# A change to a kernel

A Trainium2 kernel in raw Bass. Each change is traced through the code before it is run; then its result is given, and at the end why.

## The inputs

From the reference program:

~~~python
D_MODEL = 1024
BATCH = 1
SEQ = 256
DEPTH = 1
CHUNK = 64
Q_BLOCK = 128
MEM_LEN = 256
EPS = 1e-6
MLA_HEADS = 4
MLA_Q_RANK = 256
MLA_KV_RANK = 128
MLA_NOPE = 64
MLA_ROPE = 32
MLA_V = 128
ROPE_THETA = 10000.0
FOX_HEADS = 4
FOX_DIM = 64
CHK_HEADS = 4
CHK_DIM = 64
CHK_LEFT = 8
BAND = (CHK_LEFT + 1) * CHUNK
REL_MAX = 128
REL_SIZE = (CHUNK - 1) + REL_MAX + 1
A_WIDTH = MLA_HEADS * MLA_V
B_WIDTH = FOX_HEADS * FOX_DIM
C_WIDTH = CHK_HEADS * CHK_DIM
MIX_WIDTH = A_WIDTH + B_WIDTH + C_WIDTH
IN_SIZES = (MLA_Q_RANK, MLA_KV_RANK, MLA_ROPE,
            B_WIDTH, B_WIDTH, B_WIDTH, FOX_HEADS,
            C_WIDTH, C_WIDTH, C_WIDTH)
IN_WIDTH = sum(IN_SIZES)
IN_SPLIT_POINTS = tuple(int(v) for v in np.cumsum(IN_SIZES)[:-1])
CROSS_HEADS = 4
CROSS_DIM = 128
CROSS_WIDTH = CROSS_HEADS * CROSS_DIM
FFN_HIDDEN = ((-(-(8 * D_MODEL) // 3) + 255) // 256) * 256
DEPTH_2 = 2
N_EVEN = (DEPTH_2 + 1) // 2
N_ODD = DEPTH_2 // 2
GM_GROUPS = 4
GM_CH = D_MODEL // 8
def setup_inputs(seed=0):
    out = dict(first_inputs(seed))
    for name, value in second_inputs(seed + 1).items():
        if name != "x":
            out[name + "_2"] = value
    return out
def setup_inputs(seed=0):
    import zlib
    import numpy as np
    out = dict(_drawn_inputs(seed))
    spreads = {}
    factors = {'norm_cross': 8.0,
     'norm_mem': 6.01,
     'norm_mix_2': 5.898,
     'norm_ffn_2': 38.6,
     'ev_g_v_2': 41.723,
     'ev_b_s_2': 30.842,
     'ev_pool_scale_2': 22.169,
     'od_lam_q1_2': 64.0,
     'od_lam_k1_2': 64.0,
     'od_lam_q2_2': 131.375,
     'od_lam_k2_2': 7.397,
     'od_g_sub_2': 200.0,
     'final_norm_2': 22.5,
     'norm_ffn': 5.046}
    for name, (base, spread) in spreads.items():
        noise = np.random.default_rng([zlib.crc32(name.encode()), seed]).standard_normal(out[name].shape)
        drawn = base * np.exp(spread * noise) if base else spread * noise
        out[name] = jnp.asarray(drawn.astype(out[name].dtype))
    for name, factor in factors.items():
        out[name] = (out[name] * factor).astype(out[name].dtype)
    return out
~~~

## The kernel

This version passes the check below. Parts that the changes do not touch are left out, as marked.

~~~python
from contextlib import ExitStack
import numpy as np
import concourse.bass as bass
from concourse import mybir
P = 128
D = 1024
KT = D // P
T = 256
NB = T // P
EPS = 1e-6
NEG = -1e30
MLA_H, NOPE, ROPE, MLA_V = 4, 64, 32, 128
QK = NOPE + ROPE
FFN = 2816
FT = FFN // P
HEADS8, TOPK, NKEYS = 8, 16, 128
SETS = 2 * HEADS8
TILES = NKEYS
SUB = 2.0 ** -40
SUB_MAX = 2.0 ** 26
SUM_MAX = 3.4028234663852886e38 * SUB * SUB
LAM_INIT = 0.8 - 0.6 * float(np.exp(-0.3))
WINDOWS = (2, 4, 8, 16)
F32 = mybir.dt.float32
I32 = mybir.dt.int32
U32 = mybir.dt.uint32
F32R = mybir.dt.float32r
ALU = mybir.AluOpType
ACT = mybir.ActivationFunctionType
AX = mybir.AxisListType.X
SLOTS = 3
SLOT = 4096
E_SLOTS = 3
STEP = 6
CANDS = 16 + 7 * 8 + 8
# ... lines 36 to 43 stand in the diff
FILLERS = {("y", 0): 11, ("cross", 1): 8, ("ffn", 1): 8, ("mix_0", 0): 18, ("peer_0", 1): 10, ("sub", 0): 18, ("peer_1", 1): 10,
           "mix_1": 20, ("gu", 0): 6, ("probs", 0): 6, ("probs", 6): 6, ("probs", 8): 9, ("values", 4): 5, ("values", 6): 5, ("values", 15): 5}
COLS = {}
_at = 0
for _name, _n in (("norm_mix", 8), ("q_norm", 2), ("kv_norm", 1), ("out_norm", 8), ("norm_cross", 8),
                  ("norm_mem", 8), ("norm_ffn", 8), ("final_norm", 8), ("ada_b", 96),
                  ("norm_mix_2", 16), ("norm_ffn_2", 16), ("g_v", 4), ("pool_scale", 4), ("b_s", 4),
                  ("g_sub", 1), ("final_norm_2", 8), ("f_bias", 4)):
    COLS[_name] = (_at, _n)
    _at += _n
NCOLS = _at
def _plan():
    order = [("win", i) for i in range(5)] + [("mla",), ("ck",), ("cv",), ("wo", 0), ("wo", 1), ("wcq",), ("wco",)]
    order += [("gu", i) for i in range(FT // 2)] + [("down", i) for i in range(6)]
    order += [("ev", 0), ("ev", 1), ("ev", 2), ("evs",), ("evo", 0), ("evo", 1)] + [("pq", 0, i) for i in range(4)]
    order += [("od", i) for i in range(6)] + [("odo", 0), ("odo", 1)] + [("pq", 1, i) for i in range(4)]
    return order
STREAM = _plan()
WIN = (0, 416, 928, 1188, 1700, 1956)
IN_PARTS = [("gu", i) for i in range(FT // 2)] + [("down", i) for i in range(6)] + [("od", i) for i in range(1, 6)]
ADA_BLOCKS = 96
BLOCKS_BEHIND = {("wcq",): 3, ("gu", 0): 6, ("gu", 1): 5, ("ev", 0): 3, ("ev", 1): 3, ("pool",): 11, ("evs",): 9, ("evo", 1): 14}
BLOCKS_BEHIND |= {name: 3 for name in [("gu", i) for i in range(3, 11)] + [("down", i) for i in range(6)]}
BLOCKS_A = 59
BUFFER = [b % 3 if b < BLOCKS_A else (b - BLOCKS_A) % 7 for b in range(ADA_BLOCKS)]
assert sum(BLOCKS_BEHIND.values()) == ADA_BLOCKS
SIZE = {("mla",): 2 * 384 + 768, ("evs",): 1024, ("down", 5): 2048}
SIZE |= {("win", i): KT * (WIN[i + 1] - WIN[i]) for i in range(5)}
def gate_steps(g):
    every = range(GATE_TILES * KT * g // (T // GROUP), GATE_TILES * KT * (g + 1) // (T // GROUP))
# ... lines 74 to 77 left out
def program(nc, d, out):
    ctx = ExitStack()
    with ctx:
# ... lines 81 to 83 left out
        def sem(name):
            if name not in sems:
                sems[name] = ctx.enter_context(nc.semaphore(name))
            return sems[name]
        shared = (("HN", NB * D), ("HT", KT * T), ("ring", SLOTS * SLOT),
                  ("arena", T * NKEYS))
        with ExitStack() as whole_floats:
            hn_flat, ht_flat, ring, arena = [whole_floats.enter_context(nc.sbuf_tensor(name, [P, n], F32))[:, :] for name, n in shared]
# ... lines 92 to 98 left out
        HT = ht_flat.rearrange("p (k t) -> p k t", k=KT)
# ... lines 100 to 123 left out
        def r3(a, n):
            return a.rearrange("p (a b) -> p a b", a=n)
        w_high = r3(parts_r[:, 0:2 * SLOT], 2)
        ht_parts = [r3(parts_r[:, i * KT * T:(i + 1) * KT * T], KT) for i in (4, 5)]
# ... lines 128 to 222 left out
        pq_high = [r3(a, KT) for a in (act_parts_r[:, 0:KT * 256], hn_r, parts_r[:, ch.at - parts_at:ch.at - parts_at + KT * 256])]
        assert CHOICE_TILES * T >= KT * 256 and parts_at < ch.at <= parts_at + 3 * SLOT - KT * 256
        ht_c = [r3(behind_r[:, i * KT * T:(i + 1) * KT * T], KT) for i in range(2)]
# ... lines 226 to 243 left out
        def norm(src, dst, segs, junk=None):
            return dict(src=src, dst=dst, segs=segs, junk=junk or dst)
        whole = [(0, D)]
        NORMS = {
            "mix": norm(lambda b: X[:, b, :], lambda b: HN[:, b, :], whole),
            "mem": norm(lambda b: mem[:, b, :], lambda b: mem[:, b, :], whole,
                        lambda b: mem_t.rearrange("p k t -> p (k t)")[:, b * D:(b + 1) * D]),
            "lat": norm(lambda b: pa[:, b, 0:384], lambda b: lat_n[:, b, :], [(0, 256), (256, 384)]),
            "y": norm(lambda b: ymix[:, b, :], lambda b: HN[:, b, :], [(0, 512), (512, 768), (768, 1024)]),
            "cross": norm(lambda b: X[:, b, :], lambda b: HN[:, b, :], whole),
            "ffn": norm(lambda b: X[:, b, :], lambda b: HN[:, b, :], whole),
            "end1": norm(lambda b: X[:, b, :], lambda b: HN[:, b, :], whole),
            "mix_0": norm(lambda b: X[:, b, :], lambda b: HN[:, b, :], whole),
            "peer_0": norm(lambda b: X[:, b, :], lambda b: HN[:, b, :], whole),
            "mix_1": norm(lambda b: X[:, b, :], lambda b: HN[:, b, :], whole),
            "sub": norm(lambda b: do[:, b, :], lambda b: HN[:, b, :], [(128 * h, 128 * h + 128) for h in range(8)]),
            "peer_1": norm(lambda b: X[:, b, :], lambda b: HN[:, b, :], whole),
            "end2": norm(lambda b: X[:, b, :], lambda b: HN[:, b, :], whole),
# ... lines 262 to 277 left out
        def unit_of(kind, b, g=0):
# ... lines 279 to 284 left out
            elif kind == "fox":
                u["qk"] = []
                for h in PAIRED:
                    q = slice(64 * (h % 2), 64 * (h % 2) + 64)
# ... lines 289 to 296 left out
            elif kind == "chk":
                u["qk"] = []
                for h in PAIRED:
                    q = slice(64 * (h % 2), 64 * (h % 2) + 64)
# ... lines 301 to 309 left out
            else:
                u["qk"] = []
                for i in range(4):
                    h, q = 2 * g + i % 2, slice(64 * (i // 2), 64 * (i // 2) + 64)
# ... lines 314 to 331 left out
        def weights(name):
            s = chunk_no[name] % SLOTS
            return ring[:, s * SLOT:s * SLOT + SIZE.get(name, SLOT)]
# ... lines 335 to 350 left out
        def wait_drained(eng, name):
            i = tile_no[name]
            eng.wait_ge(sem(f"drained{i % 8}"), i // 8 + 1)
# ... lines 354 to 377 left out
        def _(pe):
# ... lines 379 to 394 left out
            def turned_in_parts(name, ht_ready=None):
                w = parts(name)
                for i in range(2):
# ... lines 398 to 400 left out
                    for j in range(2):
                        for k in range(KT):
                            if ht_ready is not None and i == j == k % 2 == 0:
                                pe.wait_ge(sem("ht_parts"), ht_ready + k // 2 + 1)
                            c = slice(i * 256 + j * P, i * 256 + (j + 1) * P)
                            mm = in_parts(t[:, j * T:(j + 1) * T], [p[:, k, c] for p in w], [h[:, k, :] for h in ht_parts], k == 0, k == KT - 1)
                    released[name] = publish(mm, (name, i))
            def rows_in_parts(name):
                pe.wait_ge(sem("ht_parts"), 8)
                w = parts(name)
                for b in range(NB):
                    t = claim((name, b))
                    for k in range(KT):
                        mm = in_parts(t, [h[:, k, b * P:(b + 1) * P] for h in ht_parts], [p[:, k, :] for p in w], k == 0, k == KT - 1)
                    released[name] = publish(mm, (name, b))
            def rows(chunk, name, src, w, n, nk=KT, norm=None, ready=None):
                for b in range(NB):
                    t = claim((name, b))
                    for k in range(nk):
                        if norm is not None and k % 4 == 0:
                            wait_drained(pe, (norm, b, k))
# ... lines 422 to 426 left out
            def turned(chunk, name, src, w, n, norm=None):
                for i in range(n // 256):
                    t = claim((name, i))
                    for j in range(2):
                        for k in range(KT):
                            if norm is not None and i == j == k % 4 == 0:
                                for b in range(NB):
                                    wait_drained(pe, (norm, b, k))
                            mm = pe.matmul(t[:, j * T:(j + 1) * T], w[:, k, i * 256 + j * P:i * 256 + (j + 1) * P],
                                           src[:, k, :], start=(k == 0), stop=(k == KT - 1))
                    released[chunk] = publish(mm, (name, i))
# ... lines 438 to 440 left out
            def turn(norm, nk=KT):
                n = NORMS[norm]
                for b in range(NB):
                    for i in range(0, nk, 4):
                        t = claim((norm, b, i))
                        if i == 0:
                            fill(t, (norm, b))
                            pe.wait_ge(sem("normed"), NB * n["no"] + b + 1)
                        for k in range(i, min(i + 4, nk)):
                            mm = pe.transpose(t[:, (k - i) * P:(k - i + 1) * P], n["dst"](b)[:, k * P:(k + 1) * P], ident)
                        publish(mm, (norm, b, i))
# ... lines 452 to 505 left out
            for i in range(5):
                wait_weights(pe, ("win", i))
                n = WIN[i + 1] - WIN[i]
                w = r3(weights(("win", i)), KT)
                (turned if i in (1, 3) else rows)(("win", i), ("win", i), HT, w, n, norm=None if i else "mix")
# ... lines 511 to 515 left out
            w = weights(("mla",))
            rows(("mla",), "mq", lat_t, r3(w[:, 0:768], 2), 384, 2, norm="lat")
# ... lines 518 to 524 left out
            turned(("ck",), "ck", mem_t, r3(weights(("ck",)), KT), 512, norm="mem")
# ... lines 526 to 529 left out
            rows(("cv",), "cv", mem_t, r3(weights(("cv",)), KT), 512)
# ... lines 531 to 536 left out
            for i in range(2):
                wait_weights(pe, ("wo", i))
                rows(("wo", i), ("wo", i), HT, r3(weights(("wo", i)), KT), 512, norm=None if i else "y")
            turn("cross")
            wait_weights(pe, ("wcq",))
            turned(("wcq",), "wcq", HT, r3(weights(("wcq",)), KT), 512, norm="cross")
# ... lines 543 to 548 left out
            w = r3(weights(("wco",)), 4)
# ... lines 550 to 558 left out
                turned_in_parts(("gu", i), ht_ready=0 if i == 0 else None)
            down = [claim(("down", b, half)) for b in range(NB) for half in range(2)]
            for c in range(6):
                if c == 5:
                    spread("end1", diag_f)
                name = ("down", c)
                nk = 4 if c < 5 else 2
                w = parts(name, nk)
                pe.wait_ge(sem("act_ready"), (4 * c + nk) // 2)
                for k in range(nk):
                    kt = 4 * c + k
                    for b in range(NB):
                        for half in range(2):
                            mm = in_parts(down[2 * b + half], [a[:, kt, b * P:(b + 1) * P] for a in (act_high, act_low)],
                                          [p[:, k, half * 512:(half + 1) * 512] for p in w], kt == 0, kt == FT - 1)
                            if kt == FT - 1:
                                released[name] = publish(mm, ("down", b, half))
                if c < 5:
                    mm.then_inc(sem("down_read"), 1)
                    released[name] = (sem("down_read"), c + 1)
            def experts(l):
                turn(f"peer_{l}")
                def key_scores(h):
                    pe.wait_ge(sem("stored"), STORED[f"pq_{l}_{h}"])
                    t = claim((f"sc_{l}", h))
                    for s in range(2):
                        for b in range(NB):
                            mm = pe.matmul(t[:, (2 * s + b) * P:(2 * s + b + 1) * P], pq_t[:, 2 * h + s, b * P:(b + 1) * P],
                                           keys_t[:, 2 * h + s, :], start=True, stop=True)
                    publish(mm, (f"sc_{l}", h))
# ... lines 589 to 608 stand in the diff
                        pe.wait_ge(sem("keys_loaded"), 16 * (l + 1))
                    if h != 1:
                        key_scores(max(h - 1, 0))
                key_scores(HEADS8 - 1)
                for bank in range(8):
                    pe.wait_ge(sem(f"drained{bank}"), (len(tile_no) - 1 - bank) // 8 + 1)
                def early_scores(n, steps):
                    if 0 in steps:
                        pe.wait_ge(sem(f"early_u{n % P_SLOTS}_arrived"), 16 * (l * len(range(n % P_SLOTS, EARLY, P_SLOTS)) + n // P_SLOTS + 1))
                        if n >= 2:
                            pe.wait_ge(sem("early_kept"), l * EARLY + n - 1)
                    for k in steps:
                        mm = pe.matmul(ps[:, 4 + n % 2, 0:T], pre_u[:, n % P_SLOTS, k * P:(k + 1) * P], HT[:, k, :],
                                       start=(k == 0), stop=(k == KT - 1))
                    if KT - 1 in steps:
                        mm.then_inc(sem("expert_scored"), 1)
                for n in range(AFTER_CHOICE):
                    early_scores(n, range(KT))
                pe.wait_ge(sem("early_kept"), l * EARLY + AFTER_CHOICE)
                pe.wait_ge(sem("chosen"), l + 1)
                for b in range(NB):
                    t = claim((f"slots_{l}", b))
                    for a in range(3):
                        mm = pe.transpose(t[:, a * P:(a + 1) * P], chosen[:, a, b, :], ident)
                    publish(mm, (f"slots_{l}", b))
                for bank in range(8):
                    pe.wait_ge(sem(f"drained{bank}"), (len(tile_no) - 1 - bank) // 8 + 1)
                for n in range(AFTER_CHOICE, CHOICE_TILES):
                    early_scores(n, range(KT))
                def gate_products(g):
# ... lines 639 to 654 left out
                def expert_scores(j, ready):
                    pe.wait_ge(sem("expert_u"), ready)
                    for k in range(KT):
                        c = slice(k * P, (k + 1) * P)
# ... lines 659 to 661 left out
                def expert_values(j, ready, first=False, last=False, low=None):
# ... lines 663 to 665 left out
                    for b in range(NB):
                        for half in range(2):
                            t, c = slice(b * P, (b + 1) * P), slice(half * 512, (half + 1) * 512)
# ... lines 669 to 694 left out
            turned(("ev", 0), ("ev", 0), HT, r3(weights(("ev", 0)), KT), 512, norm="mix_0")
            for i in (1, 2):
                wait_weights(pe, ("ev", i))
                rows(("ev", i), ("ev", i), HT, r3(weights(("ev", i)), KT), 512)
# ... lines 699 to 701 left out
            w = weights(("evs",))
# ... lines 703 to 729 left out
            for i in range(2):
                wait_weights(pe, ("evo", i))
                rows(("evo", i), ("evo", i), HT, r3(weights(("evo", i)), KT), 512, ready=None if i else even_ready)
# ... lines 733 to 737 left out
            rows(("od", 0), ("od", 0), HT, r3(weights(("od", 0)), KT), 512, norm="mix_1")
# ... lines 739 to 748 left out
            for i in range(2):
                wait_weights(pe, ("odo", i))
                rows(("odo", i), ("odo", i), HT, r3(weights(("odo", i)), KT), 512, norm=None if i else "sub")
# ... lines 752 to 758 left out
        def _(act):
            own = [0]
            def step(ins):
                own[0] += 1
                ins.then_inc(sem("act_steps"), 1)
            def settle():
                act.wait_ge(sem("act_steps"), own[0])
# ... lines 766 to 787 left out
            def gain_second(name, g, shift):
                for i in range(0, KT, 4):
                    t = wait_tile(act, (name, 1, i))
                    for k in range(i, i + 4):
                        ins = act.activation(HT[:, k, P:2 * P], t[:, (k - i) * P:(k - i + 1) * P], ACT.Identity,
# ... lines 793 to 796 left out
            def store(dst, name, func=ACT.Copy, src=None):
                t = wait_tile(act, name)
                ins = act.activation(dst, t if src is None else src(t), func)
# ... lines 800 to 806 left out
            def put(dst, name, func=ACT.Copy, src=None):
                store(dst, name, func, src)
                name_of_last[0] = name
            def high_part(name):
# ... lines 811 to 815 left out
                act.activation(weights_high(name), weights(name), ACT.Copy).then_inc(sem("weights_high"), 1)
# ... lines 817 to 869 left out
            for name, dst in (("mq_t", mq_t), ("mk_t", mk_t)):
                for b in range(NB):
                    put(dst[0:QK, :, b * P:(b + 1) * P], (name, b, 0), src=lambda t: r3(t[0:QK, :], 4))
# ... lines 873 to 914 left out
                if b:
                    act.wait_ge(sem("end_means"), 1)
                    act.activation(newton[:, 8:10], newton[:, 0:2], ACT.Sqrt).then_inc(sem("end_rooted"), 1)
                act.wait_ge(sem("x_rows"), b + 1)
                settle()
                act.activation(HN[:, b, :], x_rows[:, b, :], ACT.Square, accum_out=ss[:, mix + b:mix + b + 1]).then_inc(sem("end_squares"), 1)
            act.wait_ge(sem("end_means"), 2)
            act.activation(newton[:, 24:26], newton[:, 16:18], ACT.Sqrt).then_inc(sem("end_rooted"), 1)
            act.sem_inc(sem("rooted"), 2 * NB)
            sub = NORMS["sub"]
            def sub_squares(b):
                act.wait_ge(sem("y_ready"), 2 + b)
                for i, (lo, hi) in enumerate(sub["segs"]):
                    c = sub["col"] + 8 * b + i
                    step(act.activation(HN[:, b, lo:hi], do[:, b, lo:hi], ACT.Square, accum_out=ss[:, c:c + 1]))
            def sub_root(b):
                c = slice(sub["col"] + 8 * b, sub["col"] + 8 * b + 8)
                settle()
                act.activation(rms[:, c], ss[:, c], ACT.Sqrt, bias=vec[:, 58:59], scale=1.0 / P).then_inc(sem("rooted"), 1)
            def experts(l):
                root(f"peer_{l}", f"mix_{l}")
                gain_second(f"peer_{l}", gain_of(l, 4), mod(l, 3))
                def put_queries(h):
                    put(pq_t[:, 2 * h:2 * h + 2].rearrange("p a t -> p (a t)"), ((("pq", l, h // 2), h % 2), 0))
                    stored(f"pq_{l}_{h}")
                def put_scores(h):
                    put(sc[:, 2 * h:2 * h + 2].rearrange("p s b n -> p (s b n)"), (f"sc_{l}", h))
                    stored(f"sc_{l}_{h}")
                def query_weights_high(h):
# ... lines 944 to 959 stand in the diff
                    dst = early[:, n] if n < CHOICE_TILES else meanwhile[:, n - CHOICE_TILES]
                    act.activation(dst, ps[:, 4 + n % 2, 0:T], ACT.Gelu).then_inc(sem("early_kept"), 1)
                for n in range(AFTER_EXP):
                    keep_scores(n)
                act.wait_ge(sem("gate_in"), l + 1)
                act.activation(chosen_h[:, 2], fin_v.rearrange("p (h b) k -> p h b k", b=NB), ACT.Exp).then_inc(sem("gate_exp"), 1)
                for n in range(AFTER_EXP, CHOICE_TILES):
                    keep_scores(n)
                act.wait_ge(sem("slots"), 2 * l + 2)
                for g in range(NG):
                    act.wait_ge(sem("gates_made"), l * NG + g + 1)
                    act.activation(gates[:, g * GROUP:(g + 1) * GROUP, :], r3(ps[:, 6 + g % 2, :], GROUP)[:, :, CHOICE_TILES:], ACT.Copy)\
                       .then_inc(sem("gates_stored"), 1)
                    for n, steps in gate_steps(g):
                        if KT - 1 in steps:
                            keep_scores(n)
                    if g == NG - 6:
                        act.wait_ge(sem("expert_v0_arrived"), 16 * (l * len(range(0, TILES, E_SLOTS)) + 1))
                        act.activation(exp_vh[:, 0], exp_v[:, 0], ACT.Copy).then_inc(sem("early_v_high"), 1)
                for n in range(1, EARLY + 1):
                    act.wait_ge(sem(f"expert_v{n % E_SLOTS}_arrived"), 16 * (l * len(range(n % E_SLOTS, TILES, E_SLOTS)) + n // E_SLOTS + 1))
                    if n >= 2:
                        act.wait_ge(sem("expert_used"), l * (TILES + 1) + n)
                    act.activation(exp_vh[:, n % 2], exp_v[:, n % E_SLOTS], ACT.Copy).then_inc(sem("early_v_high"), 1)
                    if SPLIT_AT <= n < SPLIT_AT + KT:
                        k = n - SPLIT_AT
                        act.activation(ht_high[:, k], HT[:, k], ACT.Copy).then_inc(sem("ht_high"), 1)
                    if n == G2_AT + 2:
                        act.wait_ge(sem("g2_spread"), l + 1)
                        act.activation(g2_row, ps[:, 6:8, :].rearrange("p a n -> p (a n)"), ACT.Copy).then_inc(sem("g2_row"), 1)
# ... lines 990 to 1034 left out
            for a, (name, dst) in enumerate((("dq_t", dq_t), ("dk_t", dk_t))):
                for b in range(NB):
                    for h in (0, 4):
                        put(dst[:, h:h + 4, b * P:(b + 1) * P], (name, b, h), src=lambda t: r3(t, 4))
# ... lines 1039 to 1052 left out
        def _(dve):
            own = [0]
            def step(ins):
                own[0] += 1
                ins.then_inc(sem("dve_steps"), 1)
            def settle(but=0):
                if own[0] > but:
                    dve.wait_ge(sem("dve_steps"), own[0] - but)
            def minus_two_over_rms(name, b):
# ... lines 1062 to 1064 left out
                c = slice(n["col"] + b * ns, n["col"] + (b + 1) * ns)
# ... lines 1066 to 1082 left out
                    step(dve.scalar_tensor_tensor(out=r, in0=ss[:, c], scalar=SUM_MAX, in1=r, op0=ALU.is_le, op1=ALU.mult))
                    settle()
                return n, ns, r
            def scale_block(name, b):
                n, ns, r = minus_two_over_rms(name, b)
                for i, (lo, hi) in enumerate(n["segs"]):
                    ins = dve.tensor_scalar(n["dst"](b)[:, lo:hi], n["src"](b)[:, lo:hi], r[:, i:i + 1], -0.5, ALU.mult, ALU.mult)
                    if i == ns - 1:
                        ins.then_inc(sem("normed"), 1)
                    else:
                        step(ins)
            def scale(name, blocks=range(NB)):
                for b in blocks:
                    scale_block(name, b)
            def gain(name, dst, g, shift=None, nk=KT):
                ins = None
                for b in range(NB if shift is None else 1):
                    for i in range(0, nk, 4):
                        j = min(i + 4, nk)
                        t = wait_tile(dve, (name, b, i))
                        if shift is None:
                            part = dst[:, i:j, b * P:(b + 1) * P]
                            ins = dve.tensor_tensor(part, r3(t[:, 0:(j - i) * P], j - i), bc(g[:, i:j], P), ALU.mult)
                        else:
                            for k in range(i, j):
                                ins = dve.tensor_scalar(dst[:, k, b * P:(b + 1) * P], t[:, (k - i) * P:(k - i + 1) * P], g[:, k:k + 1],
                                                        shift[:, k:k + 1], ALU.mult, ALU.add)
                                if k < j - 1:
                                    step(ins)
                        drained(ins, (name, b, i))
# ... lines 1113 to 1129 stand in the diff
            def wait_own_tile(name):
                i = tile_no[name]
                dve.wait_ge(sem(f"drained{i % 8}"), i // 8 + 1)
            def add_to_x(tiles, row=None, norm=None):
                for n, ((b, half), name) in enumerate(tiles):
                    t = wait_tile(dve, name)
                    part = X[:, b, half * 512:(half + 1) * 512]
                    if row is None:
                        drained(dve.tensor_tensor(part, part, t, ALU.add), name)
                    else:
                        tmp = hn_flat[:, (2 * b + half) * 512:(2 * b + half + 1) * 512]
                        drained(dve.tensor_tensor(tmp, t, row[:, half * 512:(half + 1) * 512], ALU.mult), name)
                        wait_own_tile(name)
                        step(dve.tensor_tensor(part, part, tmp, ALU.add))
                    if half == 1:
                        for tile_ in range(n + 1):
                            wait_own_tile(tiles[tile_][1])
                        settle()
                        dve.sem_inc(sem("x_ready"), 1)
                        if b == 0 and norm is not None:
                            scale_block(norm, 0)
            def soft(u):
                k = u["no"] % 3
                for half in range(2):
                    t = wait_tile(dve, ("s", u["no"], half))
                    dst = u["s"][:, 2 * half:2 * half + 2, :]
                    if u["mask"] is None:
                        ins = dve.tensor_scalar(dst, r3(t, 2), u["scale"], None, ALU.mult)
                    else:
                        if isinstance(u["mask"], str):
# ... lines 1160 to 1162 left out
                        ins = dve.scalar_tensor_tensor(out=dst, in0=r3(t, 2), scalar=u["scale"], in1=mask, op0=ALU.mult, op1=ALU.add)
# ... lines 1164 to 1166 left out
            def weigh(u):
# ... lines 1168 to 1178 left out
                if u["kind"] in ("fox", "chk"):
                    dst = u["out"].rearrange("p (a b n) -> p b a n", a=2, b=2)
                    src = t[:, 0:n].rearrange("p (b a n) -> p b a n", a=2, b=2)
                    w = w.rearrange("p (b a) -> p b a", b=2).unsqueeze(3).to_broadcast([P, 2, 2, u["dv"]])
                else:
                    dst = r3(u["out"] if u["kind"] != "diff" else dtmp[:, k, :], 4)
                    src, w = r3(t[:, 0:n], 4), bc(w, u["dv"])
                drained(dve.tensor_tensor(dst, src, w, ALU.mult), ("o", u["no"]))
# ... lines 1187 to 1220 left out
            def diagonal(name, dst, v, n=8, factor=1.0):
                settle()
                dve.scalar_tensor_tensor(out=r3(dst[:, 0:n * P], n), in0=ident.unsqueeze(1).to_broadcast([P, n, P]), scalar=factor,
                                         in1=bc(v, P), op0=ALU.mult, op1=ALU.mult).then_inc(sem("diag"), 1)
            def rotate(dst1, dst2, x1, x2, c, s, tmp):
# ... lines 1226 to 1229 left out
                step(dve.tensor_tensor(dst1, tmp[0], tmp[1], ALU.subtract))
# ... lines 1231 to 1236 left out
            gain("mix", HT, col("norm_mix"))
# ... lines 1238 to 1271 left out
            step(dve.scalar_tensor_tensor(out=fz[:, 1], in0=fz[:, 0], scalar=0.0, in1=fz[:, 3], op0=ALU.min, op1=ALU.subtract))
# ... lines 1273 to 1281 left out
            gain("y", HT, col("out_norm"))
            add_to_x([((b, i), (("wo", i), b)) for i in range(2) for b in range(NB)], norm="cross")
            scale("cross", [1])
            gain("cross", HT, col("norm_cross"))
# ... lines 1286 to 1293 left out
            add_to_x([((b, half), ("wco", b, half)) for b in range(NB) for half in range(2)], norm="ffn")
            scale("ffn", [1])
            gain("ffn", HT, col("norm_ffn"))
            split_ht()
            for i in range(FT // 2):
# ... lines 1299 to 1302 left out
                pair = slice(2 * i, 2 * i + 2)
                step(dve.tensor_copy(act_high[:, pair], act_f[:, i % 2]))
                settle()
                dve.tensor_tensor(act_low[:, pair], act_f[:, i % 2], act_high[:, pair].bitcast(F32), ALU.subtract).then_inc(sem("act_ready"), 1)
# ... lines 1307 to 1325 left out
            def end_times_row(b):
                for half in range(2):
                    c = slice(half * 512, (half + 1) * 512)
# ... lines 1329 to 1348 left out
                m, root_, r, sq = [newton[:, 16 * b + i:16 * b + i + 2] for i in (0, 8, 10, 12)]
                dve.wait_ge(sem("end_rooted"), b + 1)
                step(dve.reciprocal(r, root_))
                settle()
                step(dve.tensor_tensor(sq, r, r, ALU.mult))
                settle()
                step(dve.tensor_tensor(sq, sq, m, ALU.mult))
                settle()
                step(dve.scalar_tensor_tensor(out=r, in0=sq, scalar=-3.0, in1=r, op0=ALU.add, op1=ALU.mult))
                settle()
                dve.tensor_scalar(HN[:, b, :], x_rows[:, b, :], r[:, 1:2], -0.5, ALU.mult, ALU.mult).then_inc(sem("normed"), 1)
            dve.sem_inc(sem("normed"), NB)
            mix_gain = mod_gain(col("norm_mix_2", 0, 8), 0, 1)
            end_add(0)
            end_times_row(0)
            end_add(1)
            end_means(0)
            end_times_row(1)
            end_scale(0)
            end_means(1)
            end_scale(1)
            def end_rows(name, dst):
                for b in range(NB):
                    r = minus_two_over_rms(name, b)[2]
                    for half in range(2):
                        c = slice(half * 512, (half + 1) * 512)
                        step(dve.scalar_tensor_tensor(out=dst[:, b, c], in0=X[:, b, c], scalar=r, in1=ps[:, 6 + half, :], op0=ALU.mult, op1=ALU.mult))
                    settle()
                    dve.sem_inc(sem("x_ready"), 1)
            def experts(l):
# ... lines 1379 to 1387 stand in the diff
                    for op in range(5):
                        for src, rest, v, at_ in chains:
                            settle(others)
                            if op == 0:
                                ins = dve.max(v[:, lo], src)
                            elif op == 1:
                                ins = dve.max_index(at_[:, lo], v[:, lo], src)
                            elif op == 2:
                                ins = dve.match_replace(rest, v[:, lo], src, 4 * NEG)
                            elif op == 3:
                                ins = dve.max(v[:, hi], rest)
                            else:
                                ins = dve.max_index(at_[:, hi], v[:, hi], rest)
                            step(ins)
                    settle()
                for i in range(4):
                    m = slice(4 * i, 4 * i + 4)
                    for h in (2 * i, 2 * i + 1):
                        dve.wait_ge(sem("stored"), STORED[f"sc_{l}_{h}"])
                        best_16([(sc[:, 2 * h + a, b, :], sw[:, a, b, :], top_v[:, a, 2 * h + b], top_i[:, a, 2 * h + b])
                                 for a in range(2) for b in range(NB)])
                    v0, v1 = top_v[:, 0, m], top_v[:, 1, m]
                    step(dve.tensor_tensor(cand[:, m, 0:16], v0[:, :, 0:1].to_broadcast([P, 4, TOPK]), v1, ALU.add))
                    step(dve.tensor_tensor(cand[:, m, 16:72].rearrange("p m (i j) -> p m i j", j=8),
                                           v0[:, :, 1:8].unsqueeze(3).to_broadcast([P, 4, 7, 8]),
                                           v1[:, :, 0:8].unsqueeze(2).to_broadcast([P, 4, 7, 8]), ALU.add))
                    step(dve.tensor_tensor(cand[:, m, 72:80], v0[:, :, 8:16], v1[:, :, 0:1].to_broadcast([P, 4, 8]), ALU.add))
                    step(dve.tensor_copy(top_f[:, :, m], top_i[:, :, m]))
                    settle()
                    best_16([(cand[:, n, :], cw[:, n, :], fin_v[:, n], fin_p[:, TOPK * n:TOPK * (n + 1)]) for n in range(4 * i, 4 * i + 4)])
                    step(dve.tensor_copy(gsum[:, 0, m], fin_v[:, m, 0]))
                    q = slice(64 * i, 64 * i + 64)
# ... lines 1420 to 1425 left out
                    step(dve.tensor_tensor(fin_v[:, m], fin_v[:, m], bc(gsum[:, 0, m], TOPK), ALU.subtract))
# ... lines 1427 to 1489 left out
                def high(dst, src):
                    return dve.tensor_copy(dst, src)
                def low(dst, src, h):
                    return dve.tensor_tensor(dst, src, h.bitcast(F32), ALU.subtract)
# ... lines 1494 to 1505 left out
                def split_ht_part(k):
                    dve.wait_ge(sem("ht_high"), l * KT + k + 1)
                    ins = low(ht_low[:, k], HT[:, k], ht_high[:, k])
# ... lines 1509 to 1607 left out
            gain("mix_0", HT, mix_gain, mod(0, 0))
# ... lines 1609 to 1617 left out
            w = weights(("evs",))
# ... lines 1619 to 1631 left out
            for b in range(NB):
                step(dve.tensor_scalar(vn[:, b, :], vg[:, b, :], bnv[:, b, 0:1], bnv[:, b, 3:4], ALU.subtract, ALU.mult))
# ... lines 1634 to 1643 left out
            for b in range(NB):
                c = slice(b * P, (b + 1) * P)
                part = HT[:, 0:4, c]
# ... lines 1647 to 1651 left out
            for g in range(0, 4, 2):
                t = wait_tile(dve, ("mixed", g))
                drained(dve.tensor_tensor(HT[:, 4 + g:6 + g, :], r3(t, 2), bc(col("pool_scale", g, 2), T), ALU.mult), ("mixed", g))
            wait_own_tile(("mixed", 2))
            dve.sem_inc(sem("h_ready"), 1)
# ... lines 1657 to 1663 left out
            gain("mix_1", HT, g, mod(1, 0))
            for half in (0, 4):
                wait_drained(dve, ("mix_1", 1, half))
            split_ht()
# ... lines 1668 to 1679 left out
            step(dve.tensor_scalar(ang[:, 1], ang[:, 1], magic, None, ALU.subtract))
# ... lines 1681 to 1707 left out
            step(dve.tensor_tensor(vec[:, 57:58], lam2[:, 1:2], lam2[:, 0:1], ALU.subtract))
            settle()
            for i in (2, 3):
                step(dve.tensor_scalar(coef[:, i:i + 1], vec[:, 57:58], LAM_INIT, None, ALU.subtract))
# ... lines 1712 to 1737 left out
            gain("sub", HT, vec[:, 56:57].to_broadcast([P, 8]))
            dve.wait_ge(sem("stored"), STORED["g1_1"])
            add_to_x([((b, i), (("odo", i), b)) for i in range(2) for b in range(NB)],
                     rt3.rearrange("p a n -> p (a n)"), "peer_1")
            experts(1)
            dve.wait_ge(sem("end_spread"), 1)
            end_rows("end2", HN)
        @block.gpsimd
        def _(pool):
            own = [0]
            def step(ins):
                own[0] += 1
                ins.then_inc(sem("pool_steps"), 1)
            def settle(but=0):
                pool.wait_ge(sem("pool_steps"), own[0] - but)
            def pick(l, i):
                m, q = slice(4 * i, 4 * i + 4), slice(64 * i, 64 * i + 64)
                pool.wait_ge(sem("picks"), POOL_GROUPS * l + i + 1)
                for a in range(2):
                    e = eq[:, i % 2, a].rearrange("p (m k n) -> p m k n", m=4, k=TOPK)
                    step(pool.tensor_tensor(e, e, top_f[:, a, m].unsqueeze(2).to_broadcast([P, 4, TOPK, TOPK]), ALU.mult))
                for n in (8, 4, 2):
                    for a in range(2):
                        e = r3(eq[:, i % 2, a], 64)
                        settle(1)
                        step(pool.tensor_tensor(e[:, :, 0:n], e[:, :, 0:n], e[:, :, n:2 * n], ALU.add))
                for a in range(2):
                    e = eq[:, i % 2, a].rearrange("p (h b k n) -> p h b k n", h=2, b=NB, n=TOPK)
                    settle(1 + a)
                    for b in range(NB):
                        step(pool.tensor_tensor(chosen_h[:, a, 2 * i:2 * i + 2, b], e[:, :, b, :, 0], e[:, :, b, :, 1], ALU.add))
                settle()
# ... lines 1770 to 1780 stand in the diff
                pool.wait_ge(sem("slots"), NB * (l + 1))
                for g in range(NG):
                    if g >= 2:
                        pool.wait_ge(sem("gates_made"), l * NG + g - 1)
                    t = g * GROUP + GROUP - 1
                    pool.tensor_scalar(hot[:, g % 2, 1, GROUP - 1, :], iota, slots_t[:, 1, t:t + 1], slots_t[:, 2, t:t + 1],
                                       ALU.is_equal, ALU.mult).then_inc(sem("hot_last"), 1)
        @block.sync
        def _(sp):
            for b in range(NB):
                sp.dma_start(X[:, b, :], d["x"][:, b * D:(b + 1) * D]).then_inc(sem(f"x_loaded{b}"), 16)
            sp.dma_start(cols[:, :], d["cols"]).then_inc(sem("consts"), 16)
            sp.dma_start(ident, d["perm"][:, 0:P]).then_inc(sem("consts"), 16)
            sp.dma_start(iota, d["perm"][:, P:2 * P]).then_inc(sem("consts"), 16)
            def load(i):
                name = STREAM[i]
                if i >= SLOTS:
                    s, v = released[STREAM[i - SLOTS]]
                    sp.wait_ge(s, v)
                sp.dma_start(weights(name), d["stream"][i, :, 0:SIZE.get(name, SLOT)]).then_inc(sem(f"arrived{i % SLOTS}"), 16)
            def load_experts(l):
                base = l * TILES
                base_v = l * (TILES + 1)
                u, v = d["experts_u"][l], d["experts_v"][l]
                def fetch_early(n):
                    if n >= P_SLOTS:
                        sp.wait_ge(sem("expert_scored"), base + n - P_SLOTS + 1)
                    sp.dma_start(pre_u[:, n % P_SLOTS], u[n]).then_inc(sem(f"early_u{n % P_SLOTS}_arrived"), 16)
                def fetch_u(s, src, free=None):
# ... lines 1810 to 1818 left out
                def chunk_read(i):
                    s, v = released[("pq", l, i)]
# ... lines 1821 to 1875 left out
            for i in range(2, len(STREAM)):
# ... lines 1877 to 1888 left out
                if name == ("ck",):
                    sp.wait_ge(sem("h_ready"), H_READY["mem"])
# ... lines 1891 to 1894 left out
                if name in (("pq", 0, 3), ("pq", 1, 3)):
                    load_experts(name[1])
                if name == ("pq", 0, 3):
# ... lines 1898 to 1904 left out
H_READY = {n: i + 1 for i, n in enumerate(("mix", "lat", "mem", "y", "cross", "ffn", "mix_0", "even_y", "peer_0", "mix_1", "sub", "peer_1"))}
X_READY = {n: NB * (i + 1) for i, n in enumerate(("wo", "wco", "down", "end1", "mix_0", "peer_0", "mix_1", "peer_1", "end2"))}
def head_stores(l):
    return [f"pq_{l}_0", f"sc_{l}_0", f"pq_{l}_1"] + [n for h in range(2, HEADS8) for n in (f"pq_{l}_{h}", f"sc_{l}_{h - 1}")] + [f"sc_{l}_{HEADS8 - 1}"]
# ... lines 1909 to 1914 left out
def _layout(a):
# ... lines 1916 to 1920 left out
    for i, name in enumerate(STREAM):
        kind, j = name[0], name[1] if len(name) > 1 else 0
        c = slice(512 * j, 512 * j + 512)
# ... lines 1924 to 1947 left out
        elif kind == "pq":
# ... lines 1949 to 2006 left out
~~~

## The check

Each version is built for the chip and then run in the instruction-level simulator with its race detector on. The run must end, and the outputs must be finite and agree with the reference within bounds. A version can fail by a data race, a semaphore race, a deadlock, NaN or inf, wrong values, a read of memory that it has not written, or a refusal by the build. The simulator fills memory that was never written with NaN and refuses most reads of bytes that still belong to an earlier tile. The race detector takes semaphore waits and drains, with what follows from them, as order. Queue order serves between TensorE's matmuls and transposes, except in the row-tile case below; on another engine it does not order a compute instruction's write after an earlier compute instruction's read, whatever the distance. It also counts as data races, when nothing orders them, two engines on one PSUM bank and 32-partition quadrant, reads included; two matmuls from different row tiles of one tiling mode into one bank and quadrant; and two Pool instructions in which different Q7 cores both read or both write the same 16 partitions, the cores being counted from each operand's start partition. A wait on an engine's compute instruction covers its earlier compute instructions. Most reads of SBUF or PSUM bytes last written under another tensor's name are refused, padding included.

## Change 1, to the kernel above

~~~diff
--- before.py
+++ after.py
@@ -36,8 +36,9 @@
 GROUP = 4
 P_SLOTS = 4
 POOL_GROUPS = 3
+PLAIN_HEADS = 2
 CHOICE_TILES, GATE_TILES = 14, 12
-AFTER_CHOICE, AFTER_EXP = 12, 8
+AFTER_CHOICE, AFTER_EXP = 12, 10
 FIRST, SPLIT_AT, G2_AT = 2, 14, 24
 EARLY = CHOICE_TILES + GATE_TILES
 LATE = TILES - EARLY
@@ -589,20 +590,18 @@
                 def queries_in_parts(h):
                     name, j = ("pq", l, h // 2), h % 2
                     t = claim(((name, j), 0))
-                    pe.wait_ge(sem("pq_low"), l * (HEADS8 - 1) + h)
+                    pe.wait_ge(sem("pq_low"), l * (HEADS8 - PLAIN_HEADS) + h - PLAIN_HEADS + 1)
                     high, low = pq_high[h % 3], r3(weights_low(name), KT)[:, :, j * 256:(j + 1) * 256]
                     for i in range(2):
                         c = slice(i * P, (i + 1) * P)
                         for k in range(KT):
-                            if h == 1 and i == k % 2 == 0:
-                                pe.wait_ge(sem("choice_ht"), l * 4 + k // 2 + 1)
                             mm = in_parts(t[:, i * T:(i + 1) * T], (high[:, k, c], low[:, k, c]), [x[:, k, :] for x in ht_c], k == 0, k == KT - 1)
                     released[name] = publish(mm, ((name, j), 0))
                 for h in range(HEADS8):
-                    if h == 0:
-                        name = ("pq", l, 0)
+                    if h < PLAIN_HEADS:
+                        name, j = ("pq", l, h // 2), h % 2
                         wait_weights(pe, name)
-                        turned(name, (name, 0), HT, r3(weights(name), KT)[:, :, 0:256], 256, norm=f"peer_{l}")
+                        turned(name, (name, j), HT, r3(weights(name), KT)[:, :, j * 256:(j + 1) * 256], 256, norm=None if h else f"peer_{l}")
                     else:
                         queries_in_parts(h)
                     if h == 0:
@@ -944,16 +943,23 @@
                     name, j = ("pq", l, h // 2), h % 2
                     wait_weights(act, name)
                     act.activation(pq_high[h % 3], r3(weights(name), KT)[:, :, j * 256:(j + 1) * 256], ACT.Copy).then_inc(sem("pq_high"), 1)
-                query_weights_high(1)
-                query_weights_high(2)
+                act.wait_ge(sem("h_ready"), H_READY[f"peer_{l}"])
+                settle()
+                for half in (0, 4):
+                    wait_drained(act, (f"peer_{l}", 1, half))
+                for q in range(4):
+                    k = slice(2 * q, 2 * q + 2)
+                    act.activation(ht_c[0][:, k], HT[:, k], ACT.Copy).then_inc(sem("choice_high"), 1)
+                for h in range(PLAIN_HEADS, PLAIN_HEADS + 2):
+                    query_weights_high(h)
                 for h in range(HEADS8):
                     put_queries(h)
-                    if 1 <= h < HEADS8 - 3:
+                    if PLAIN_HEADS <= h < HEADS8 - 3:
                         query_weights_high(h + 3)
                     if h != 1:
                         put_scores(max(h - 1, 0))
                     if h == 0:
-                        query_weights_high(3)
+                        query_weights_high(PLAIN_HEADS + 2)
                 put_scores(HEADS8 - 1)
                 def keep_scores(n):
                     act.wait_ge(sem("expert_scored"), l * TILES + n + 1)
@@ -1113,17 +1119,17 @@
                 wait_own_tile((name, b, i))
                 settle()
                 dve.sem_inc(sem("h_ready"), 1)
-            def split_ht(dst=ht_parts, signal="ht_parts"):
+            def split_ht():
                 quarter = [slice(2 * q, 2 * q + 2) for q in range(4)]
-                step(dve.tensor_copy(dst[0][:, quarter[0]], HT[:, quarter[0]]))
+                step(dve.tensor_copy(ht_parts[0][:, quarter[0]], HT[:, quarter[0]]))
                 for q in range(4):
                     if q < 3:
-                        step(dve.tensor_copy(dst[0][:, quarter[q + 1]], HT[:, quarter[q + 1]]))
+                        step(dve.tensor_copy(ht_parts[0][:, quarter[q + 1]], HT[:, quarter[q + 1]]))
                         settle(1)
                     else:
                         settle()
                     k = quarter[q]
-                    dve.tensor_tensor(dst[1][:, k], HT[:, k], dst[0][:, k].bitcast(F32), ALU.subtract).then_inc(sem(signal), 1)
+                    dve.tensor_tensor(ht_parts[1][:, k], HT[:, k], ht_parts[0][:, k].bitcast(F32), ALU.subtract).then_inc(sem("ht_parts"), 1)
             def low_part(name):
                 dve.wait_ge(sem("weights_high"), split_no[name] + 1)
                 dve.tensor_tensor(weights_low(name), weights(name), weights_high(name).bitcast(F32), ALU.subtract).then_inc(sem("weights_low"), 1)
@@ -1379,9 +1385,10 @@
                 g = mod_gain(col("norm_ffn_2", 8 * l, 8), l, 4)
                 scale(f"peer_{l}", [1])
                 gain(f"peer_{l}", HT, g, mod(l, 3))
-                for half in (0, 4):
-                    wait_drained(dve, (f"peer_{l}", 1, half))
-                split_ht(ht_c, "choice_ht")
+                for q in range(4):
+                    k = slice(2 * q, 2 * q + 2)
+                    dve.wait_ge(sem("choice_high"), 4 * l + q + 1)
+                    dve.tensor_tensor(ht_c[1][:, k], HT[:, k], ht_c[0][:, k].bitcast(F32), ALU.subtract).then_inc(sem("choice_ht"), 1)
                 lo, hi = slice(0, 8), slice(8, 16)
                 def best_16(chains):
                     others = len(chains) - 1
@@ -1770,11 +1777,12 @@
                 pool.sem_inc(sem("picked"), 1)
             def query_weights_low(l, h):
                 name, c = ("pq", l, h // 2), slice(256 * (h % 2), 256 * (h % 2) + 256)
-                pool.wait_ge(sem("pq_high"), l * (HEADS8 - 1) + h)
+                pool.wait_ge(sem("pq_high"), l * (HEADS8 - PLAIN_HEADS) + h - PLAIN_HEADS + 1)
                 pool.tensor_tensor(r3(weights_low(name), KT)[:, :, c], r3(weights(name), KT)[:, :, c], pq_high[h % 3].bitcast(F32),
                                    ALU.subtract).then_inc(sem("pq_low"), 1)
             for l in range(2):
-                for h in range(1, HEADS8):
+                pool.wait_ge(sem("choice_ht"), 4 * (l + 1))
+                for h in range(PLAIN_HEADS, HEADS8):
                     query_weights_low(l, h)
                 for i in range(POOL_GROUPS):
                     pick(l, i)
~~~

### Trace

1. Hunks in order.
 - Constants: `PLAIN_HEADS = 2` is new, and `AFTER_EXP` goes from 8 to 10.
 - PE: head 1 moves from `queries_in_parts` to `turned` on plain `HT`. The `pq_low` value is renumbered, and PE's `choice_ht` wait goes.
 - ACT: it waits for `h_ready`, its own steps and two `drained` counts, then writes `ht_c[0]` in quarters with `choice_high`. `query_weights_high` now covers heads 2 to 7.
 - DVE: `split_ht` loses its arguments.
 - DVE in `experts`: it waits on `choice_high` and writes only `ht_c[1]`.
 - Pool: `pq_high` is renumbered, a `choice_ht` wait is added, and the loop starts at head 2.

2. Do the six-per-layer counts agree?
 - ACT calls `query_weights_high` for 2 and 3, then for 4 inside h=0. The loop `PLAIN_HEADS <= h < HEADS8 - 3` then gives 5, 6, 7 at h=2, 3, 4. That is six increments, in head order.
 - Pool waits on `l * 6 + h - 1`. In layer 0 this is 1 for head 2, 3 for head 4 and 6 for head 7. In layer 1 it is 7 to 12.
 - PE waits on `pq_low` with the same expression, and Pool increments it six times in the same order. Every value is reachable and names the right head.

3. Does head 1 use the right tile and weights?
 - `turned(name, (name, j), ...)` claims `((name, j), 0)`, here `((("pq", l, 0), 1), 0)`. `put_queries(1)` reads exactly that name.
 - The weight slice is `[:, :, 256:512]`, and with n=256 the loop has i=0 and j=0,1. The output halves are `t[:, 0:256]` and `t[:, 256:512]`, the layout of the parts version.
 - `released[chunk]` is set by head 0 and overwritten by head 1's later publish. Chunk 0 now has no ACT or Pool reader, so that release covers its last read.
 - Is `HT` complete for head 1? Its `norm` is None, but head 0 on the same queue waited for both blocks at k=0 and k=4. That wait already orders the `HT` writes before head 1.

4. PE lost its `choice_ht` wait; is `ht_c` still ordered before head 2?
 - DVE ends each quarter with `.then_inc(sem("choice_ht"), 1)`, four per layer. Pool does `pool.wait_ge(sem("choice_ht"), 4 * (l + 1))` before its first low part.
 - PE's head 2 waits for `pq_low` 1 (7 in layer 1), which Pool increments after that wait. The chain also carries ACT's write of `ht_c[0]`, since DVE waited on `choice_high`. It closes by transitivity, all eight k included.

5. Are ACT's reads of `HT` ordered?
 - Block 0 is written by DVE in `gain`, which ends with `wait_own_tile`, `settle()` and `dve.sem_inc(sem("h_ready"), 1)`. ACT waits for 9 (peer_0) or 12 (peer_1) in the printed tuple.
 - Block 1 is ACT's own. The tail of `gain_second` is left out, but PE waits on the same drained counts for those tiles before reading `HT`. ACT now waits on them too, through `wait_drained(act, (f"peer_{l}", 1, half))`.
 - `wait_drained` takes any engine, and the instructions that meet it were issued before it. No self-wait arises.

6. Could that `h_ready` wait close a cycle?
 - DVE must finish `scale` for block 1 and `gain` for block 0. These need roots, which ACT gives in `root` beforehand, and PE transposes.
 - PE's `turn` needs `normed`. Neither needs anything that ACT issues after `gain_second`. DVE then blocks on `choice_high`, which ACT issues next without waiting on later DVE work.

7. DVE dropped its drained waits and its own high copy.
 - Its read of `HT[:, k]` block 1 is covered by `choice_high` at `4 * l + q + 1`: 1 to 4, then 5 to 8. ACT issues those after the drained waits. Block 0 was settled before `h_ready`.
 - `ht_c[0]` quarter q precedes increment q+1. Both operands are SBUF floats, with the bitcast as before.

8. Does ACT's write of `ht_c[0]` overtake an older reader in `behind_r`?
 - Earlier DVE work, with all the waits DVE had made, reaches ACT through `h_ready`. PE's earlier work reaches it through the peer transposes. So ACT knows at least what DVE knew when it used to write these bytes.
 - Rounding is comparable: ACT writes the float32r high part and DVE subtracts what was written.

9. Buffers `pq_high[h % 3]`.
 - Head 2 uses index 2 (`parts_r`), head 3 index 0 (`act_parts_r`) and head 4 index 1 (`hn_r`). Head 3's write now comes before `put_queries(0)`.
 - Could an old occupant of `act_parts_r` still be read? PE's work before the peer transposes and DVE's before `h_ready` are behind ACT. In layer 1, Pool's layer-0 head 6 read was behind a PE head that ACT had waited for. The full alias list is left out.
 - `hn_r` is written at h=0, after all the peer transposes.
 - Reuse: head 5 overwrites index 2 after `put_queries(2)`. PE's head 2 had waited for Pool's low part, so both readers are done. Heads 6 and 7 follow `put_queries(3)` and `put_queries(4)` likewise.

10. Ring and deadlock.
 - ACT now waits for chunk 1 first, then for chunk 2 at h=0. With three slots, chunk 2 needs `("evo", 1)` or `("odo", 1)` released, both before the peer norm. Chunk 3 needs chunk 0, released by head 1, while ACT first asks for it at h=3 after `put_queries(3)`. No cycle shows. The lines on SP before each load are left out.
 - Pool's low parts for chunk 1 onwards keep their destinations. Chunk 0's low half is no longer written and no longer read.

11. `AFTER_EXP` = 10.
 - ACT keeps 0 to 9 before `gate_in`. `keep_scores(9)` needs `expert_scored` l*128+10. PE's `early_scores(9)` needs `early_kept` l*26+8, which ACT has given by then.
 - PE's wait for `l * EARLY + 12` is met after `gate_exp`, when ACT goes on to 10 and 11. DVE raises `gate_in` from choosing that needs stored scores and Pool's first pick. `chosen` comes later on either count.
 - Do columns `early[:, 8]` and `early[:, 9]` alias something DVE reads while choosing? The layout is left out, and this stays as residue.
 - SP's `fetch_early(9)` waits for `expert_scored` base+6, which is met. Other waits around it are unseen.

12. Remaining callers of `split_ht()` pass no arguments, so the inlined `ht_parts` and its semaphore match. No stale `dst` or `signal` remains.

13. Weighing. No printed line leads to a fault. The riskiest new access is ACT writing `ht_c[0]` from `HT`, closed by `act.wait_ge(sem("h_ready"), ...)` with `wait_drained`. PE's read of it is closed by Pool's `choice_ht` wait followed by `pq_low`. What remains is hidden aliasing: the earlier head-3 write in `act_parts_r` and early tiles 8 and 9, either of which would show as a race. The forecast is a pass.

Verdict before the run: it passes the check (chance of passing: 82 in 100).

### Result

The version passed the check.

## Why change 1 passed

A near version failed with a data race:

~~~text
RaceCondition: Single-core race (core 0)
READ(HT) without proper synchronization with prior op WRITE(HT) which is Activation instruction #179, but this READ is only synchronized with Activation instructions through #178.
Prior Instruction I-7578 : ACT Activation wait:S[filled7]>=19 out=[dt.float32@HT_set+128:[[2048, 128], [1, 128]]] in=[dt.float32@ps_set+3584:[[4096, 128], [1, 128]], dt.float32@MOD_set+24:[[96, 128], [1, 1]], dt.float32@vec_set+8:[[64, 128], [1, 1]], 0] func=ActivationFunctionType.Identity  update:S[act_steps]++1
[cut]
~~~

From that version to this one:

~~~diff
--- before.py
+++ after.py
@@ -945,4 +945,7 @@
                     act.activation(pq_high[h % 3], r3(weights(name), KT)[:, :, j * 256:(j + 1) * 256], ACT.Copy).then_inc(sem("pq_high"), 1)
                 act.wait_ge(sem("h_ready"), H_READY[f"peer_{l}"])
+                settle()
+                for half in (0, 4):
+                    wait_drained(act, (f"peer_{l}", 1, half))
                 for q in range(4):
                     k = slice(2 * q, 2 * q + 2)
~~~

The easiest place to break is ACT's new read of `HT`. `gain_second` writes the second 128 columns of each `HT[:, k]` on ACT, and the new copies `act.activation(ht_c[0][:, k], HT[:, k], ACT.Copy)` read them soon after on the same engine.

The near version had only the `h_ready` wait there. Its message names an ACT Identity write of 128 columns at `HT_set+128` with `update:S[act_steps]++1`, which is block 1 of k=0. It says the read was synchronised with Activation instructions only through #178, while the write is #179. The reader's line is cut; it is likely the first new copy. `h_ready` reports DVE's block 0 and does not cover this later ACT write.

The added lines are `settle()`, which waits for all `act_steps` so far, and `wait_drained(act, (f"peer_{l}", 1, half))` for both tiles. After them every block 1 write has completed. Whether one of the two would be enough was not run.

The deciding rule, that ACT's queue order alone does not order this read after the write, rests on the message, since the two versions differ only by these waits.

DVE's `HT` read then follows through `choice_high`, at `4 * l + q + 1`. Before the change DVE made the high copy itself, after its own drained waits.

On a chip. No chip run of this version is shown, and a pass in the simulator leaves that open.

The trace in hindsight. The forecast was right. Step 5 decided it: it asked whether ACT's reads of `HT` are ordered, separated DVE's block 0 from ACT's own block 1, and closed the second with the `wait_drained` line. Step 13 named the same access as the riskiest. Step 5 did not weigh `settle()`, although the racing write increments `act_steps`.

Steps 5, 8, 9, 10 and 11 rested partly on left-out lines: the tail of `gain_second`, the aliases of `behind_r` and `act_parts_r`, SP's loads and the layout of the early tiles. The pass settles, for the checker, the doubts about the earlier head 3 write and early tiles 8 and 9.

To carry over. When a copy moves onto the engine that itself wrote part of the source, check for a wait on that engine's own last writes; another engine's ready signal may cover only the other part.
